# A change to a kernel

A Trainium2 kernel in raw Bass. Each change is traced through the code before it is run; then its result is given, and at the end why.

## The inputs

From the reference program:

~~~python
D_MODEL = 1024
BATCH = 1
SEQ = 1024
DEPTH = 1
DEC_BATCH = 8
DEC_SEQ = 16
PAST_LEN = 256
CHUNK = 64
MIX_WIDTH = D_MODEL
POOL_WIDTH = MIX_WIDTH // 2
POOL_GROUPS = 4
POOL_GROUP_DIM = POOL_WIDTH // POOL_GROUPS
POOL_WINDOWS = (2, 4, 8, 16)
POOL_HIST = max(POOL_WINDOWS) - 1
GMLP_WIDTH = MIX_WIDTH - POOL_WIDTH
GMLP_HEADS = 4
GMLP_HEAD_DIM = GMLP_WIDTH // GMLP_HEADS
GMLP_CHUNK = 128
PEER_HEADS = 8
PEER_NKEYS = 128
PEER_EXPERTS = PEER_NKEYS * PEER_NKEYS
PEER_TOPK = 16
PEER_DKEY = 256
PEER_DHALF = PEER_DKEY // 2
PEER_BLOCK = 256
N_MOD = 6
EPS = 1e-6
kernel_name = "hybrid_pool_gmlp_peer_stream_step"
_drawn_inputs = setup_inputs
def setup_inputs(seed: int = 0) -> dict:
    key = jax.random.key(seed)
    ks = jax.random.split(key, 24)
    f32 = jnp.float32
    nrm = lambda k, shape, s: (jax.random.normal(k, shape, f32) * s).astype(f32)
    D = D_MODEL
    return {
        "x_prompt": nrm(ks[0], (BATCH, SEQ, D), 1.0),
        "x_sample": nrm(ks[1], (DEC_BATCH, DEC_SEQ, D), 1.0),
        "cache_pool": nrm(ks[2], (DEPTH, DEC_BATCH, POOL_HIST, POOL_WIDTH), 1.0),
        "c_prompt": nrm(ks[3], (BATCH, D), 1.0),
        "c_sample": nrm(ks[4], (DEC_BATCH, D), 1.0),
        "w_ada": nrm(ks[5], (DEPTH, D, N_MOD * D), 0.5 * D ** -0.5),
        "b_ada": nrm(ks[6], (DEPTH, N_MOD * D), 0.01),
        "g_norm1": 1.0 + nrm(ks[7], (DEPTH, D), 0.02),
        "w_in": nrm(ks[8], (DEPTH, D, POOL_WIDTH + 2 * GMLP_WIDTH), D ** -0.5),
        "pool_w": nrm(ks[9], (DEPTH, POOL_GROUPS, POOL_GROUP_DIM, POOL_GROUP_DIM), POOL_GROUP_DIM ** -0.5),
        "pool_scale": 1.0 + nrm(ks[10], (DEPTH, POOL_WIDTH), 0.02),
        "gmlp_norm_g": 1.0 + nrm(ks[11], (DEPTH, GMLP_WIDTH), 0.02),
        "gmlp_ws": nrm(ks[12], (DEPTH, GMLP_HEADS, GMLP_CHUNK, GMLP_CHUNK), GMLP_CHUNK ** -0.5),
        "gmlp_bs": nrm(ks[13], (DEPTH, GMLP_HEADS, GMLP_CHUNK), 0.02),
        "w_out": nrm(ks[14], (DEPTH, MIX_WIDTH, D), MIX_WIDTH ** -0.5),
        "g_norm2": 1.0 + nrm(ks[15], (DEPTH, D), 0.02),
        "peer_wq": nrm(ks[16], (DEPTH, D, PEER_HEADS * PEER_DKEY), D ** -0.5),
        "peer_keys": nrm(ks[17], (DEPTH, PEER_HEADS, 2, PEER_NKEYS, PEER_DHALF), PEER_DHALF ** -0.5),
        "peer_u": nrm(ks[18], (DEPTH, PEER_EXPERTS, D), D ** -0.5),
        "peer_v": nrm(ks[19], (DEPTH, PEER_EXPERTS, D), PEER_HEADS ** -0.5),
        "g_final": 1.0 + nrm(ks[20], (D,), 0.02),
    }
def setup_inputs(seed=0):
    import zlib
    import numpy as np
    out = dict(_drawn_inputs(seed))
    spreads = {}
    factors = {'b_ada': 4.083,
     'g_norm1': 2.884,
     'pool_scale': 8.0,
     'gmlp_norm_g': 7.663,
     'gmlp_bs': 22.408,
     'g_norm2': 24.644,
     'g_final': 8.916}
    for name, (base, spread) in spreads.items():
        noise = np.random.default_rng([zlib.crc32(name.encode()), seed]).standard_normal(out[name].shape)
        drawn = base * np.exp(spread * noise) if base else spread * noise
        out[name] = __import__('jax').numpy.asarray(drawn.astype(out[name].dtype))
    for name, factor in factors.items():
        out[name] = (out[name] * factor).astype(out[name].dtype)
    return out
~~~

## The kernel

This version passes the check below. Parts that the changes do not touch are left out, as marked.

~~~python
import concourse.bass as bass
from concourse import mybir
from contextlib import ExitStack
F32 = mybir.dt.float32
F32R = mybir.dt.float32r
BF16 = mybir.dt.bfloat16
U32 = mybir.dt.uint32
ALU = mybir.AluOpType
ACT = mybir.ActivationFunctionType
AX = mybir.AxisListType
P = 128
D = 1024
KD = D // P
HALF = 512
PROMPT_TILES = 8
TILES = 9
PICKED = 4
MIXED = PICKED - 1
DENSE = TILES - PICKED
# ... lines 20 to 22 left out
GROUPS = 4
HEADS = 8
TOPK = 16
NKEYS = 128
# ... lines 27 to 33 stand in the diff
SHIFT1, SCALE1, GATE1, SHIFT2, SCALE2, GATE2 = range(MODS)
SHARED = KD * ZW
WQ_SHARED = SHARED // (KD * HALF)
class Order:
# ... lines 38 to 54 left out
def query_weights(shared, b):
    return shared[:, b * KD * HALF:(b + 1) * KD * HALF].rearrange("p (k n) -> p k n", k=KD)
# ... lines 57 to 68 left out
def modulation(nc, ctx, c_prompt, c_sample, w_ada, b_ada, g1, g2, ident_in, w_in, shared, mod_rows):
    S = sems(nc, "mod", "c_in ident bias norm_g silu cT_ps cT w0 w1 w2 rows_ps rows scaled stored w_in")
    NC = 1 + STREAMS
    CHUNKS = MODS * D // HALF
    w_in_sb = input_weights(shared)
    with ExitStack() as mem:
# ... lines 75 to 80 left out
        w = [sbuf(nc, mem, f"w_ada{s}", [P, KD, HALF]) for s in range(3)]
        rows = sbuf(nc, mem, "mod_rows_sb", [NC, MODS, D])
        cT_ps = psum(nc, mem, "cT_ps", [P, KD, 16])
        rows_ps = [psum(nc, mem, f"rows_ps{s}", [NC, HALF]) for s in range(2)]
# ... lines 85 to 88 left out
        def _(sp):
# ... lines 90 to 92 left out
            for c in range(CHUNKS):
                if c >= 3:
                    sp.wait_ge(S.rows_ps, c - 2)
                sp.dma_start(w[c % 3][:, :, :], w_view[:, :, c * HALF:(c + 1) * HALF]).then_inc(w_loaded[c % 3], 16)
# ... lines 97 to 105 left out
        def _(act):
            act.wait_ge(S.c_in, 32)
            nc.scalar.activation(c_silu[:, :], c_rows[:, :], ACT.Silu).then_inc(S.silu, 1)
            for m in range(MODS):
                if m in (SCALE1, SCALE2):
                    act.wait_ge(S.scaled, 2 * (m // 3) + 2)
# ... lines 112 to 116 left out
        def _(dve):
# ... lines 118 to 121 left out
            for c in range(CHUNKS):
                m, half = c // 2, slice(c % 2 * HALF, (c % 2 + 1) * HALF)
                dve.wait_ge(S.rows_ps, c + 1)
                nc.vector.tensor_tensor(rows[:, m, half], rows_ps[c % 2][:, :], bias[:, c * HALF:(c + 1) * HALF],
                                        ALU.add).then_inc(S.rows, 1)
                if m in (SCALE1, SCALE2):
                    dve.wait_ge(S.rows, c + 1)
                    nc.vector.scalar_tensor_tensor(out=rows[:, m, half], in0=rows[:, m, half], scalar=1.0,
                                                   in1=norm_g[:, m // 3, half], op0=ALU.add, op1=ALU.mult)\
                        .then_inc(S.scaled, 1)
# ... lines 132 to 147 left out
class Tile:
    def __init__(self, j, offset=0):
# ... lines 150 to 154 left out
        self.first = known and self.n == 0
        self.last = self.sample = known and self.n == TILES - 1
    def after(self, k):
        return Tile(self.j, self.offset + k)
def mixing(nc, ctx, x_prompt, x_sample, cache_pool, pool_w, pool_scale, gmlp_g, gmlp_ws, gmlp_bs, w_out, wq,
           ident_in, bands_in, shared, mod_rows, x1_rows, h2_rows, h2T_tiles, pool_prompt_out, pool_sample_out,
           v_sample_out):
    S = sems(nc, "mix", "passed consts early mods_in mods_sample w_out_in x0 x1 r0 r1 ws_ps ws_sb wm bs_rep zero "
                             "sumsq mean rstd h_scaled h hT_ps hT z_ps zp zu zv v_squared v_summed vmean vrstd "
                             "v_scaled vn diff diffT pool pool_mixed gmlp_ps s_biased gmlp_mixed mix mix_read "
                             "x1_ready sumsq2 mean2 rstd2 h2_scaled h2 h2T_ps h2T x1_out0 x1_out1 h2_out h2T_out outs wq")
    x_loaded, r_loaded = [S.x0, S.x1], [S.r0, S.r1]
    w_in_sb = input_weights(shared)
    x1_stored = [S.x1_out0, S.x1_out1]
    with ExitStack() as mem:
# ... lines 170 to 174 left out
        hist = sbuf(nc, mem, "hist", [STREAMS * HIST, HALF])
        pool_w_sb = sbuf(nc, mem, "pool_w_sb", [P, GROUPS, P])
        pool_scale_sb = sbuf(nc, mem, "pool_scale_sb", [P, GROUPS])
        gmlp_g_sb = sbuf(nc, mem, "gmlp_g_sb", [P, HALF])
# ... lines 179 to 185 left out
        sumsq = sbuf(nc, mem, "sumsq", [P, 1])
# ... lines 187 to 193 left out
        p = [sbuf(nc, mem, f"p{s}", [P, HALF]) for s in range(2)]
# ... lines 195 to 202 left out
        x1 = [sbuf(nc, mem, f"x1_in{s}", [P, D]) for s in range(2)]
        gated = sbuf(nc, mem, "gated_mix", [P, D])
# ... lines 205 to 207 left out
        z_ps = psum(nc, mem, "z_ps", [P, 3, HALF])
        mix_ps = psum(nc, mem, "mix_ps", [P, 2, HALF])
# ... lines 210 to 215 left out
        def periods(eng, period):
# ... lines 217 to 221 left out
            for t in range(6, TILES):
                period(Tile(3, t - 6))
        @block.sync
        def _(sp):
# ... lines 226 to 232 left out
            def load_residual(t):
                wait(sp, x1_stored[t.s], t.half * 16)
                sp.dma_start(x1[t.s][:, :], src(t)).then_inc(r_loaded[t.s], 16)
# ... lines 236 to 241 left out
            for b in range(STREAMS):
                span = slice(b * STEP, (b + 1) * STEP)
# ... lines 244 to 258 left out
            sp.dma_start(x1[0][:, :], src(Tile(0))).then_inc(r_loaded[0], 16)
            sp.dma_start(x1[1][:, :], src(Tile(0, 1))).then_inc(r_loaded[1], 16)
# ... lines 261 to 264 left out
            def period(t):
                if not (t.last or t.after(1).last):
                    load_x(t.after(2))
                if not (t.first or t.last):
                    load_residual(t.after(1))
            periods(sp, period)
            sp.wait_ge(S.zp, TILES)
# ... lines 272 to 274 left out
            sp.wait_ge(S.z_ps, TILES * 3)
            for b in range(WQ_SHARED):
                sp.dma_start(query_weights(shared, b),
                             wq[:, b * HALF:(b + 1) * HALF].rearrange("(k p) n -> p k n", p=P)).then_inc(S.wq, 16)
            sp.wait_ge(S.vn, TILES)
# ... lines 280 to 284 left out
        def _(pool):
# ... lines 286 to 288 left out
            def root(t):
                pool.wait_ge(S.mean, t.n + 1)
                pool.tensor_tensor(rstd[:, :], mean[:, :], power[:, 0:1], ALU.pow).then_inc(S.rstd, 1)
# ... lines 292 to 294 left out
            def store_x1(t):
                pool.wait_ge(S.h2, t.n + 1)
                pool.sem_inc(S.passed, 1)
                pool.dma_start(x1_rows[bass.ds(t.n, 1), :, :].rearrange("a p d -> p (a d)"), x1[t.s][:, :])\
# ... lines 299 to 311 left out
            def period(t):
                if not t.first:
                    root_x1(t.after(-1))
                if not (t.last or t.after(1).last):
                    root(t.after(2))
                if not t.first:
# ... lines 318 to 322 left out
            root(Tile(0))
# ... lines 324 to 326 left out
            root(Tile(0, 1))
            head_roots(Tile(0))
            periods(pool, period)
            root_x1(Tile(0, TILES - 1))
            store_x1(Tile(0, TILES - 1))
            store_h2(Tile(0, TILES - 1))
            store_h2T(Tile(0, TILES - 1))
            pool.wait_ge(S.x1_out0, 16 * 5)
            pool.wait_ge(S.x1_out1, 16 * 4)
            pool.wait_ge(S.h2_out, 16 * TILES)
            pool.wait_ge(S.h2T_out, 16 * TILES)
        @block.scalar
        def _(act):
            def square_x(t):
                act.wait_ge(x_loaded[t.s], (t.half + 1) * 16)
                wait(act, S.mean, t.n)
                nc.scalar.activation(squares[:, :], x[t.s][:, :], ACT.Square, accum_out=sumsq[:, :])\
                    .then_inc(S.sumsq, 1)
            def square_x1(t):
                act.wait_ge(S.x1_ready, t.n + 1)
                wait(act, S.mean2, t.n)
                nc.scalar.activation(squares2[:, :], x1[t.s][:, :], ACT.Square, accum_out=sumsq2[:, :])\
                    .then_inc(S.sumsq2, 1)
            def copy_hT(t):
                act.wait_ge(S.hT_ps, t.n + 1)
                wait(act, S.z_ps, t.n * 3)
                for half in (slice(0, 4), slice(4, 8)):
                    nc.scalar.activation(hT[:, half, :], t_ps[:, half, :], ACT.Copy).then_inc(S.hT, 1)
            def copy_h2T(t):
                act.wait_ge(S.h2T_ps, t.n + 1)
                wait(act, S.h2T_out, t.n * 16)
                for half in (slice(0, 4), slice(4, 8)):
# ... lines 359 to 371 left out
            def period(t):
                if not t.last:
                    copy_hT(t.after(1))
                if not t.first:
# ... lines 376 to 383 left out
                if not t.first:
# ... lines 385 to 394 left out
            square_x1(Tile(0, TILES - 1))
            copy_h2T(Tile(0, TILES - 1))
        @block.vector
        def _(dve):
            def norm_x(t):
                kind = int(t.sample)
                dve.wait_ge(S.sumsq, t.n + 1)
                nc.vector.tensor_scalar(mean[:, :], sumsq[:, :], 1.0 / D, EPS, ALU.mult, ALU.add).then_inc(S.mean, 1)
                dve.wait_ge(S.rstd, t.n + 1)
                wait(dve, S.hT_ps, t.n)
                nc.vector.scalar_tensor_tensor(out=h[:, :], in0=x[t.s][:, :], scalar=rstd[:, :],
                                               in1=mods[:, kind, SCALE1, :], op0=ALU.mult, op1=ALU.mult)\
                    .then_inc(S.h_scaled, 1)
                dve.wait_ge(S.h_scaled, t.n + 1)
                nc.vector.tensor_tensor(h[:, :], h[:, :], mods[:, kind, SHIFT1, :], ALU.add).then_inc(S.h, 1)
            def mean_x1(t):
                dve.wait_ge(S.sumsq2, t.n + 1)
                nc.vector.tensor_scalar(mean2[:, :], sumsq2[:, :], 1.0 / D, EPS, ALU.mult, ALU.add)\
                    .then_inc(S.mean2, 1)
            def norm_x1(t):
# ... lines 415 to 422 left out
                nc.vector.tensor_tensor(h2[:, :], h2[:, :], mods[:, kind, SHIFT2, :], ALU.add).then_inc(S.h2, 1)
            def norm_v(t):
                dve.wait_ge(S.zv, t.n + 1)
                nc.vector.tensor_tensor(vsq[:, :, :], v[:, :, :], v[:, :, :], ALU.mult).then_inc(S.v_squared, 1)
                dve.wait_ge(S.v_squared, t.n + 1)
                nc.vector.tensor_reduce(vsum[:, :], vsq[:, :, :], AX.X, ALU.add).then_inc(S.v_summed, 1)
                dve.wait_ge(S.v_summed, t.n + 1)
                nc.vector.tensor_scalar(vsum[:, :], vsum[:, :], 1.0 / P, EPS, ALU.mult, ALU.add).then_inc(S.vmean, 1)
                dve.wait_ge(S.vrstd, t.n + 1)
                nc.vector.tensor_tensor(v[:, :, :], v[:, :, :], vrstd[:, :].rearrange("p (g c) -> p g c", c=1)
                                        .to_broadcast([P, GROUPS, P]), ALU.mult).then_inc(S.v_scaled, 1)
# ... lines 434 to 437 left out
            def mix_gmlp(t):
# ... lines 439 to 443 left out
                nc.vector.tensor_tensor(mixT[:, 4:8, :], uT[:, :, :], sT[:, :, :], ALU.mult).then_inc(S.gmlp_mixed, 1)
# ... lines 445 to 449 left out
            def add_mix(t):
                dve.wait_ge(S.mix, t.n + 1)
                nc.vector.tensor_tensor(gated[:, :], mix_ps[:, :, :].rearrange("p a n -> p (a n)"),
                                        mods[:, int(t.sample), GATE1, :], ALU.mult).then_inc(S.mix_read, 1)
                dve.wait_ge(S.mix_read, t.n + 1)
                dve.wait_ge(r_loaded[t.s], (t.half + 1) * 16)
                nc.vector.tensor_tensor(x1[t.s][:, :], x1[t.s][:, :], gated[:, :], ALU.add).then_inc(S.x1_ready, 1)
# ... lines 457 to 490 left out
        def _(pe):
# ... lines 492 to 542 left out
            def transpose_h2(t):
                pe.wait_ge(S.h2, t.n + 1)
                if t.last or t.after(1).last:
                    pe.wait_ge(S.hT, TILES * 2)
# ... lines 547 to 590 left out
def routing(nc, ctx, wq, keys, u_table, v_table, ident_in, shared, h2_rows, h2T_tiles, gate_blocks, picks):
    S = sems(nc, "route", "passed consts wq experts_in iota h2 keys_ps keysT q_ps q qT_ps qT scores "
                               "scores_used shifted exp gate_ready keyed slotsT_ps slotsT left_hot left "
                               "right_hot right place_ps placed out0 out1 best_key key_wide first_keyed dve expert picked row_in used "
                               "u0 u1 u2 u3 u4 u5 u6 u7")
# ... lines 596 to 599 left out
    with ExitStack() as mem:
# ... lines 601 to 621 left out
        total = sbuf(nc, mem, "total", [P, HEADS])
# ... lines 623 to 665 left out
        def _(sp):
# ... lines 667 to 671 left out
            sp.dma_start(wq_sb[3], wq[:, 3 * HALF:4 * HALF].rearrange("(k p) n -> p k n", p=P)).then_inc(S.wq, 16)
# ... lines 673 to 685 left out
            sp.wait_ge(S.q_ps, TILES * 4)
# ... lines 687 to 689 left out
            for d in range(DENSE):
                sp.dma_start(ff[:, d, :], h2T_tiles[PICKED + d, :, :]).then_inc(S.experts_in, 16)
# ... lines 692 to 696 left out
        def _(pool):
# ... lines 698 to 708 left out
            def place(t):
                d = t - FIRST_DENSE
                pool.wait_ge(S.slotsT, t * 2 + 2)
                for b in range(BATCHES):
                    wait_for_placed(pool, d, b)
                    pool.wait_ge(S.right_hot, d * BATCHES + b + 1)
                    nc.gpsimd.tensor_tensor(
                        right[b % 2][:, :, :], right_hot[b % 2][:, :, :].rearrange("p i t -> p t i"),
                        gateT[:, b * BATCH:(b + 1) * BATCH].rearrange("p (t o) -> p t o", o=1)
                        .to_broadcast([P, BATCH, NKEYS]), ALU.mult).then_inc(S.right, 1)
# ... lines 719 to 723 left out
            for slot in range(DOTS_EARLY):
# ... lines 725 to 727 left out
        def _(act):
# ... lines 729 to 744 left out
            def take_index(t):
                act.wait_ge(S.slotsT_ps, t + 1)
                if ORDER[t] < MIXED:
# ... lines 748 to 810 left out
        def _(dve):
# ... lines 812 to 818 left out
            low, high = slice(0, 8), slice(8, 16)
            def two_lists(t, rows):
# ... lines 821 to 832 left out
                nc.vector.memset(total[:, :], 0.0).then_inc(S.scores_used, 1)
# ... lines 834 to 845 left out
            def best_pairs(t, rows):
                first, second = best4[:, :, 0, :], best4[:, :, 1, :]
                for at, a, nb in ((slice(0, NW), slice(0, WIDE), TOPK), (slice(NW, SUMS), slice(WIDE, TOPK), 4)):
                    na = a.stop - a.start
                    own.mark(nc.vector.tensor_tensor(
                        sums[:, :, at].rearrange("p h (a b) -> p h a b", a=na),
                        first[:, :, a].rearrange("p h (a o) -> p h a o", o=1).to_broadcast([P, HEADS, na, nb]),
                        second[:, :, 0:nb].rearrange("p h (o b) -> p h o b", o=1).to_broadcast([P, HEADS, na, nb]),
                        ALU.add))
# ... lines 855 to 874 left out
            def chosen_ranks(t, rows):
# ... lines 876 to 887 left out
                own.mark(nc.vector.tensor_tensor(
                    ranks[:, :], ranks[:, :], narrow[:, :, :].rearrange("p (o h) k -> p o h k", o=1)
                    .to_broadcast([P, 2, HEADS, TOPK]), ALU.mult))
                rows(12)
                own.settle()
                own.mark(nc.vector.tensor_tensor(ranks[:, :], ranks[:, :], digits[:, 0:2], ALU.add))
                rows(13)
                own.settle()
                own.mark(nc.vector.scalar_tensor_tensor(
                    out=rank[:, 0], in0=narrow[:, :, :], scalar=-float(NW // 4 - WIDE), in1=ranks[:, 0],
                    op0=ALU.mult, op1=ALU.add))
# ... lines 899 to 908 left out
                nc.vector.tensor_tensor(hit[:, 0:HEADS], hit[:, 0:HEADS], key_wide[:, :, :, :], ALU.mult)\
# ... lines 910 to 912 left out
                own.mark(nc.vector.tensor_tensor(hit[:, HEADS:HP], hit[:, HEADS:HP], key_wide[:, :, :, :], ALU.mult))
                dve.wait_ge(S.first_keyed, t + 1)
                own.settle()
                for n in (8, 4, 2):
                    own.then(nc.vector.tensor_tensor(hit[:, :, 0:n, :], hit[:, :, 0:n, :], hit[:, :, n:2 * n, :],
                                                     ALU.add))
                nc.vector.tensor_tensor(slots[:, 0:2, :, :].rearrange("p s h k -> p (s h) k"), hit[:, :, 0, :],
                                        hit[:, :, 1, :], ALU.add).then_inc(S.keyed, 1)
            def expert_ids(t):
                dve.wait_ge(S.keyed, t + 1)
                nc.vector.scalar_tensor_tensor(out=slots[:, 0, :, :], in0=slots[:, 0, :, :], scalar=float(NKEYS),
                                               in1=slots[:, 1, :, :], op0=ALU.mult, op1=ALU.add).then_inc(S.expert, 1)
# ... lines 925 to 927 left out
            def use(slot):
                dve.wait_ge(row_loaded[slot % 8], slot // 8 * 16 + 16)
                nc.vector.tensor_tensor_reduce(out=fetched[:, slot % 8, :], in0=fetched[:, slot % 8, :], in1=token_row,
                                               scale=1.0, scalar=0.0, op0=ALU.mult, op1=ALU.add,
                                               accum_out=acts[:, 0, slot:slot + 1]).then_inc(S.used, 1)
            def softmax(t):
                dve.wait_ge(S.exp, t + 1)
                own.then(nc.vector.tensor_reduce(total[:, :], soft[:, :, :], AX.X, ALU.add))
                own.then(nc.vector.reciprocal(total[:, :], total[:, :]))
                nc.vector.tensor_tensor(slots[:, 2, :, :], soft[:, :, :],
                                        total[:, :].rearrange("p (h o) -> p h o", o=1)
                                        .to_broadcast([P, HEADS, TOPK]), ALU.mult).then_inc(S.gate_ready, 1)
# ... lines 940 to 1060 left out
        whole = [[sbuf(nc, again, n.format("all"), [P, width])[:, :] for n in row] for row in names]
    rest = [[sbuf(nc, mem, n.format("lo"), [P, width], F32R)[:, :] for n in row] for row in names]
    return whole, rest
def experts(nc, ctx, u_table, v_table, g_final, ident_in, shared, mod_rows, x1_rows, h2_rows, sums_rows, gate_blocks,
# ... lines 1065 to 1071 stand in the diff
    EB = EXPERTS // P
    PAIRS = EB // 2
    TOKENS = DENSE * P
    GROUPS_A = 2
    GROUP = TOKENS // GROUPS_A
# ... lines 1077 to 1097 stand in the diff
        ident = sbuf(nc, mem, "ident_d", [P, P])
        h_hi = sbuf(nc, mem, "h_hi", [P, KD, TOKENS], F32R)
        h_lo = sbuf(nc, mem, "h_lo", [P, KD, TOKENS], F32R)
        uT_hi = [sbuf(nc, mem, f"uT_hi{s}", [P, KD, P], F32R) for s in range(2)]
# ... lines 1102 to 1112 left out
        sumsq = sbuf(nc, mem, "sumsq_d", [P, TILES])
        mean = sbuf(nc, mem, "mean_d", [P, TILES])
        rstd = sbuf(nc, mem, "rstd_d", [P, TILES])
        h_raw = [ff[:, t, :] for t in range(DENSE)]
        sums, added = quads[1][0], token_row
        x1 = [sums, quads[0][3], sums, quads[0][3], *rows, sums]
        g_last = quads[1][1]
        gate2 = [quads[1][2], quads[1][3]]
        def total(t):
            if t >= PICKED:
                return ff[:, t - PICKED, :]
            return added if t == MIXED else quads[0][t]
        u_loaded = [S.u0, S.u1]
        v_loaded = [[S.v00, S.v01], [S.v10, S.v11]]
        gates_loaded = [S.gates0, S.gates1]
# ... lines 1128 to 1134 stand in the diff
        mixed = [S.mixed0, S.mixed1]
        uT_ps = psum(nc, mem, "uT_ps", [P, KD, P])
        a_ps = [psum(nc, mem, f"a_ps{n}", [P, HALF]) for n in range(GROUPS_A)]
        y_ps = [psum(nc, mem, f"y_ps{n}", [P, HALF]) for n in range(RING)]
        picked_ps = [psum(nc, mem, f"picked_ps{n}", [P, HALF]) for n in range(2)]
        block = mem.enter_context(nc.Block())
        def pairs(eng, pair):
            bounds = (0, *range(MIX, MIX_END + 1, SEGMENT), PAIRS)
            for s, (first, end) in enumerate(zip(bounds, bounds[1:]), -1):
                pair(first, first % 2, s, opens=s)
                looped = (end - first - 1 - 2 * int(end == PAIRS)) // 2
                at = first + 1
# ... lines 1147 to 1153 left out
        def _(sp):
# ... lines 1155 to 1167 left out
            def store(t):
# ... lines 1169 to 1172 left out
                sp.dma_start(dst, total(t)).then_inc(S.stored, 16)
            def pair(c):
                parity = c % 2
                if c in SPANS[1:PICKED]:
                    t = SPANS.index(c)
                    sp.wait_ge(S.used, rows_before(c))
                    sp.dma_start(token_row, h2_rows[t, :, :]).then_inc(S.row_in, 16)
                if c + 1 < PAIRS:
                    load_u(c * 2 + 3, 1)
                if c > MIX and c <= MIX_END and (c - MIX) % SEGMENT == 0:
# ... lines 1183 to 1185 left out
                if c + 1 < PAIRS:
                    wait(sp, S.m, c * 2 * GROUPS_A)
                    load_gates(c + 1, 1 - parity)
                if c + 2 < PAIRS:
                    load_u(c * 2 + 4, 0)
                if c + 1 < PAIRS:
                    wait(sp, S.y_ps, c * OUTPUTS)
                    for j in range(2):
                        load_v(c + 1, 1 - parity, j)
            def load_x1(n):
                sp.dma_start(x1[n], x1_rows[n, :, :]).then_inc(x1_loaded[n], 16)
            def load_last():
                sp.wait_ge(mixed[0], MIXED_PAIRS)
                sp.wait_ge(mixed[1], MIXED_PAIRS)
                sp.dma_start(gate2[0], mod_rows[0, GATE2, :].partition_broadcast(P)).then_inc(S.gate2_0, 16)
                sp.dma_start(g_last, g_final.partition_broadcast(P)).then_inc(S.g_last, 16)
                for b in range(STREAMS):
                    sp.dma_start(gate2[1][b * STEP:(b + 1) * STEP, :],
                                 mod_rows[1 + b, GATE2, :].partition_broadcast(STEP)).then_inc(S.gate2_1, 16)
                load_x1(1)
                sp.wait_ge(S.sums_out, 16 * MIXED)
                for t in range(MIXED):
                    sp.dma_start(total(t), sums_rows[t, :, :]).then_inc(sums_in[t], 16)
                load_x1(0)
            load_gates(0, 0)
            load_u(2, 0)
            for j in range(2):
# ... lines 1213 to 1227 stand in the diff
            sp.wait_ge(S.sumsq, MIXED)
            load_x1(TILES - 1)
            for n in range(TILES):
                sp.wait_ge(S.final, n + 1)
                store(n)
            sp.wait_ge(S.stored, TILES * 16)
        @block.gpsimd
        def _(pool):
# ... lines 1236 to 1238 left out
            def fetch_row(n):
# ... lines 1240 to 1243 left out
                t, slot = min((n + DOTS_EARLY) // P, PICKED - 1), (n + DOTS_EARLY) % P
# ... lines 1245 to 1257 left out
            def fetch_half(c, half, rows):
                mixes = MIX <= c < MIX_END
                if mixes and c > MIX:
                    pool.wait_ge(mixed[half], c - MIX)
                for q, after in ((1, 0), (2, 1), (3, 2), (0, len(rows) - 3)):
                    if mixes:
                        fetch_v(c, half, q)
                    for n in rows[:after]:
                        fetch_row(n)
# ... lines 1267 to 1273 stand in the diff
                    pool.wait_ge(sums_in[n], 16)
                pool.tensor_tensor(total(n), total(n), gate2[int(n == TILES - 1)], ALU.mult).then_inc(S.weighted, 1)
            def root(n):
                pool.wait_ge(S.mean, n + 1)
                pool.tensor_tensor(rstd[:, n:n + 1], mean[:, n:n + 1], power[:, :], ALU.pow).then_inc(S.rstd, 1)
            for n in range(4):
                fetch_row(n)
            pool.wait_ge(S.h_lo, DENSE)
            pool.memset(ff[:, :, :], 0.0).then_inc(S.zero, 1)
# ... lines 1283 to 1308 stand in the diff
                nc.scalar.activation(h_hi[:, :, t * P:(t + 1) * P], h_raw[t].rearrange("p (k t) -> p k t", k=KD),
                                     ACT.Copy).then_inc(S.h_hi, 1)
            def uT(e, s):
                act.wait_ge(S.uT_ps, e + 2)
# ... lines 1313 to 1326 left out
            def take_sums(t):
                act.wait_ge(S.mixed1, (t + 1) * SEGMENT)
                for n in range(2):
# ... lines 1330 to 1336 stand in the diff
                t = (c - MIX) // SEGMENT
                if opens and t:
                    take_sums(t - 1)
                uT(c * 2 + 1, 1)
                if c > 1:
                    act.wait_ge(S.y_ps, (c - 1) * OUTPUTS)
                gelu(c, parity, 0, 0)
                if opens and t < MIXED:
                    act.wait_ge(S.turned, t + 1)
                    nc.scalar.activation(mT[:, :], picked_ps[0][:, 0:P], ACT.Gelu).then_inc(S.slot_act, 1)
                if c == SPANS[PICKED]:
                    act.wait_ge(S.used, DOTS)
                    nc.scalar.activation(acts[:, MIXED % 2, :], acts[:, MIXED % 2, :], ACT.Gelu).then_inc(S.slot_act, 1)
                gelu(c, parity, 0, 1)
                round_m(c, parity, 0)
                if c < PAIRS - 1:
                    uT(c * 2 + 2, 0)
                split_v(c, parity, 0)
                gelu(c, parity, 1, 0)
# ... lines 1356 to 1363 stand in the diff
                    .then_inc(S.uT_hi, 1)
            for t in range(DENSE):
# ... lines 1366 to 1372 stand in the diff
            dve.sem_inc(S.y_free, RING)
            def uT(e, s):
                for n in range(2):
                    dve.wait_ge(S.uT_hi, e * 2 + n + 1)
                    part = slice(n * 4, n * 4 + 4)
                    nc.vector.tensor_tensor(uT_lo[s][:, part, :], uT_ps[:, part, :], uT_hi[s][:, part, :].bitcast(F32),
                                            ALU.subtract).then_inc(S.uT_lo, 1)
            def weigh(c, j, n):
# ... lines 1381 to 1385 left out
                nc.vector.tensor_tensor(part, part, gates[c % 2][:, n * per:(n + 1) * per, j, :], ALU.mult)\
# ... lines 1387 to 1395 left out
            def collect(c, n):
                if c < 0:
                    return
                dve.wait_ge(S.y_ps, c * OUTPUTS + n + 1)
                part = ff[:, n // 2, (n % 2) * HALF:(n % 2 + 1) * HALF]
                nc.vector.tensor_tensor(part, part, y_ps[n % RING][:, :], ALU.add).then_inc(S.y_free, 1)
            def use(n):
# ... lines 1403 to 1405 left out
                t, slot = (n + DOTS_EARLY) // P, (n + DOTS_EARLY) % P
# ... lines 1407 to 1411 left out
                nc.vector.tensor_tensor_reduce(out=rows[n % 4], in0=rows[n % 4], in1=token_row,
                                               scale=1.0, scalar=0.0, op0=ALU.mult, op1=ALU.add,
                                               accum_out=acts[:, t % 2, slot:slot + 1]).then_inc(S.used, 1)
            def add_row(n):
                slot = n - DOTS
                weight = acts[:, MIXED % 2, slot:slot + 1]
                dve.wait_ge(row_loaded[n % 4], n // 4 * 16 + 16)
                if slot == 0:
                    dve.wait_ge(S.slot_act, PICKED)
                    nc.vector.tensor_tensor(acts[:, MIXED % 2, :], acts[:, MIXED % 2, :], gatesT[:, MIXED, :], ALU.mult)\
                        .then_inc(S.mT, 1)
                    dve.wait_ge(S.mT, PICKED)
                    nc.vector.tensor_scalar(added, rows[n % 4], weight, None, ALU.mult).then_inc(S.used, 1)
                else:
                    dve.wait_ge(S.used, n)
                    nc.vector.scalar_tensor_tensor(out=added, in0=rows[n % 4], scalar=weight, in1=added,
                                                   op0=ALU.mult, op1=ALU.add).then_inc(S.used, 1)
            def weigh_slots(t):
                dve.wait_ge(S.slot_act, t + 1)
                nc.vector.tensor_tensor(mT[:, :], mT[:, :], gatesT[:, t, :], ALU.mult).then_inc(S.mT, 1)
                dve.wait_ge(S.mT, t + 1)
            def spread_half(c, half):
# ... lines 1434 to 1439 left out
                nc.vector.scalar_tensor_tensor(
                    out=spread[:, half, :, :],
                    in0=column[:, :].rearrange("p (o k) -> p o k", o=1).to_broadcast([P, 4, 32]), scalar=float(at),
                    in1=mT[:, :].rearrange("p (q c) -> p q c", q=4)[:, :, at:at + 1].to_broadcast([P, 4, 32]),
                    op0=ALU.is_equal, op1=ALU.mult).then_inc(spread_done[half], 1)
            def pair(c):
# ... lines 1446 to 1457 stand in the diff
                collect(c - 1, 1)
                if opens:
                    weigh_slots((c - MIX) // SEGMENT)
                    spread_half(c, 0)
                elif not late:
                    uses(1)
                spread_half(c, 1)
                weigh(c, 0, 1)
                collect(c - 1, 2)
                collect(c - 1, 3)
# ... lines 1468 to 1501 stand in the diff
                nc.vector.tensor_tensor(total(n), total(n), x1[n], ALU.add).then_inc(S.summed, 1)
            def mean_of(n):
                dve.wait_ge(S.sumsq, n + 1)
                nc.vector.tensor_scalar(mean[:, n:n + 1], sumsq[:, n:n + 1], 1.0 / D, EPS, ALU.mult, ALU.add)\
                    .then_inc(S.mean, 1)
            def normed(n):
                if n == 0:
                    dve.wait_ge(S.g_last, 16)
                dve.wait_ge(S.rstd, n + 1)
                nc.vector.scalar_tensor_tensor(out=total(n), in0=total(n), scalar=rstd[:, n:n + 1], in1=g_last,
                                               op0=ALU.mult, op1=ALU.mult).then_inc(S.final, 1)
            uT(0, 0)
            for t in range(DENSE):
                dve.wait_ge(S.h_hi, t + 1)
                tok = slice(t * P, (t + 1) * P)
                nc.vector.tensor_tensor(h_lo[:, :, tok], h_raw[t].rearrange("p (k t) -> p k t", k=KD),
                                        h_hi[:, :, tok].bitcast(F32), ALU.subtract).then_inc(S.h_lo, 1)
            dve.wait_ge(S.column, 1)
            for c in range(PAIRS):
                if c == 1:
# ... lines 1522 to 1560 stand in the diff
            pe.sem_inc(S.uT_ps, 1)
            pe.wait_ge(S.consts, 16)
            def transpose_u(e, c, s):
                pe.wait_ge(u_loaded[s], c * 16 + 16)
# ... lines 1565 to 1568 left out
            def first_product(e, s, n):
# ... lines 1570 to 1574 left out
                tok = slice(n * GROUP, (n + 1) * GROUP)
# ... lines 1576 to 1580 left out
            def second_product(c, parity, outputs):
# ... lines 1582 to 1587 left out
                for n in outputs:
                    tok = slice(n // 2 * P, (n // 2 + 1) * P)
                    col = slice((n % 2) * HALF, (n % 2 + 1) * HALF)
                    pe.wait_ge(S.y_free, c * OUTPUTS + n + 1)
                    for j in range(2):
                        for m, (lhs, rhs) in enumerate(((m_lo, v_hi), (m_hi, v_lo), (m_hi, v_hi))):
                            last = nc.tensor.matmul(y_ps[n % RING][:, :], lhs[j][parity][:, tok],
                                                    rhs[j][parity][:, col],
                                                    start=j == 0 and m == 0, stop=j == 1 and m == 2)
                    last.then_inc(S.y_ps, 1)
            def turn_acts(t):
                pe.wait_ge(S.used, (t + 1) * P - DOTS_EARLY)
# ... lines 1600 to 1602 left out
            def mix_picked(c, half, opens, closes):
                pe.wait_ge(spread_done[half], c - (MIX - 1))
                pe.wait_ge(quad_loaded[half], (c - (MIX - 1)) * 64)
                for n in range(2):
                    for q in range(4):
                        last = nc.tensor.matmul(picked_ps[n][q * 32:(q + 1) * 32, :], spread[:, half, q, :],
                                                quads[half][q][:, n * HALF:(n + 1) * HALF],
                                                start=opens and half == 0, stop=closes and half == 1)
                last.then_inc(mixed[half], 1)
            def pair(c, parity, s, opens=None):
                final = isinstance(c, int) and c == PAIRS - 1
                flags = (opens is not None, isinstance(c, int) and (c + 1 - MIX) % SEGMENT == 0)
                mixes = 0 <= s < MIXED
# ... lines 1616 to 1634 left out
            pairs(pe, pair)
            second_product(PAIRS - 1, 1, range(OUTPUTS))
def program(nc, a, outs):
    y_prompt, y_sample, pool_prompt_out, pool_sample_out, v_sample_out = outs
    with ExitStack() as ctx:
        mod_rows = nc.dram_tensor("mod_rows", (1 + STREAMS, MODS, D), F32, kind="Internal").ap()
        x1_rows = nc.dram_tensor("x1_rows", (TILES, P, D), F32, kind="Internal").ap()
        h2T_tiles = nc.dram_tensor("h2T_tiles", (TILES, P, D), F32, kind="Internal").ap()
        h2_rows = nc.dram_tensor("h2_rows", (TILES, P, D), F32, kind="Internal").ap()
        sums_rows = nc.dram_tensor("sums_rows", (PICKED, P, D), F32, kind="Internal").ap()
# ... lines 1645 to 1653 left out
        picks = (sbuf(nc, ctx, "ids", [P, PICKED, P], U32), sbuf(nc, ctx, "idsT", [P, MIXED, P], U32),
                 sbuf(nc, ctx, "gatesT", [P, PICKED, P]), sbuf(nc, ctx, "acts", [P, 2, P]))
# ... lines 1656 to 1697 left out
~~~

## The check

Each version is built for the chip and then run in the instruction-level simulator with its race detector on. The run must end, and the outputs must be finite and agree with the reference within bounds. A version can fail by a data race, a semaphore race, a deadlock, NaN or inf, wrong values, a read of memory that it has not written, or a refusal by the build. The simulator fills memory that was never written with NaN and refuses most reads of bytes that still belong to an earlier tile. The race detector takes semaphore waits and drains, with what follows from them, as order. Queue order serves between TensorE's matmuls and transposes, except in the row-tile case below; on another engine it does not order a compute instruction's write after an earlier compute instruction's read, whatever the distance. It also counts as data races, when nothing orders them, two engines on one PSUM bank and 32-partition quadrant, reads included; two matmuls from different row tiles of one tiling mode into one bank and quadrant; and two Pool instructions in which different Q7 cores both read or both write the same 16 partitions, the cores being counted from each operand's start partition. A wait on an engine's compute instruction covers its earlier compute instructions. Most reads of SBUF or PSUM bytes last written under another tensor's name are refused, padding included.

## Change 1, to the kernel above

~~~diff
--- before.py
+++ after.py
@@ -27,7 +27,7 @@
 BLOCK = 64
 BLOCKS = DENSE * P // BLOCK
 BATCH = 8
-DOTS_EARLY = 64
+DOTS_EARLY = 32
 NEG = -3.0e38
 EPS = 1e-6
 MODS = 6
@@ -1065,7 +1065,7 @@
             picks, y_prompt, y_sample):
     S = sems(nc, "exp", "passed consts zero h_hi h_lo u0 u1 gates0 gates1 v00 v01 v10 v11 uT_ps uT_hi uT_lo act_ps gelu "
                              "m m_hi m_lo v_hi0 v_hi1 v_lo0 v_lo1 y_ps y_free g_last gate2_0 gate2_1 "
-                             "x1_0 x1_1 x1_2 x1_3 x1_4 x1_5 x1_6 x1_7 x1_8 weighted summed "
+                             "x1_0 x1_1 x1_2 x1_3 x1_4 x1_5 x1_6 x1_7 x1_8 weighted summed parted "
                              "sumsq mean rstd final stored column row_in row0 row1 row2 row3 used quad0 quad1 "
                              "turned slot_act mT spread0 spread1 mixed0 mixed1 sums sums_out sums0 sums1 sums2")
     EXPERTS = NKEYS * NKEYS
@@ -1077,21 +1077,22 @@
     OUTPUTS = 2 * DENSE
     RING = 2
     SEGMENT = 16
-    SPANS = (0, 7, 21, 35, 49, 63)
+    SPANS = (0, 10, 23, 36, 49, 63)
     DOTS = PICKED * P - DOTS_EARLY
     ROWS = DOTS + P
+    TURN = 7
     MIX = SPANS[1]
     MIX_END = MIX + MIXED * SEGMENT
     MIXED_PAIRS = MIXED * SEGMENT
     def rows_before(c):
         s = max(n for n in range(len(SPANS)) if SPANS[n] <= c)
-        start = max(s * P - DOTS_EARLY, 0)
+        first, pairs = SPANS[s], SPANS[min(s + 1, len(SPANS) - 1)] - SPANS[s]
         if c >= SPANS[-1]:
             return ROWS
-        count = P if s else P - DOTS_EARLY
-        return start + count * (c - SPANS[s]) // (SPANS[s + 1] - SPANS[s])
-    def within(n):
-        return min(max(n, 0), MIXED)
+        if s == 0:
+            return (P - DOTS_EARLY) * c // pairs
+        start = s * P - DOTS_EARLY
+        return start + (TURN + (P - TURN) * (c - first - 1) // (pairs - 1) if c > first else 0)
     with ExitStack() as mem:
         ff, u, token_row, rows = expert_memory(shared)
         ids, idsT, gatesT, acts = picks
@@ -1128,7 +1129,7 @@
         sums_in = [S.sums0, S.sums1, S.sums2]
         row_loaded = [S.row0, S.row1, S.row2, S.row3]
         x1_loaded = [S.x1_0, S.x1_1, S.x1_2, S.x1_3, S.x1_4, S.x1_5, S.x1_6, S.x1_7, S.x1_8]
-        LAST = MIX_END + 1
+        L = MIX_END
         quad_loaded = [S.quad0, S.quad1]
         v_hi_done, v_lo_done = [S.v_hi0, S.v_hi1], [S.v_lo0, S.v_lo1]
         spread_done = [S.spread0, S.spread1]
@@ -1213,15 +1214,12 @@
                 load_v(0, 0, j)
             for c in range(PAIRS):
                 pair(c)
-                if c == LAST:
+                if c == L:
                     load_last()
-                if LAST + 2 <= c < LAST + 4:
-                    n = c - LAST
-                    sp.wait_ge(S.sumsq, n - 1)
-                    load_x1(n)
-            for n in range(max(PAIRS - LAST, 2), 4):
-                sp.wait_ge(S.sumsq, n - 1)
-                load_x1(n)
+                if c == L + 2:
+                    for n in range(2, PICKED):
+                        sp.wait_ge(S.sumsq, n - 1)
+                        load_x1(n)
             sp.wait_ge(S.used, ROWS)
             for n in range(PICKED, TILES - 1):
                 load_x1(n)
@@ -1267,7 +1265,7 @@
                     rows = rows[after:]
             def gated(n):
                 if n >= PICKED:
-                    pool.wait_ge(S.y_free, RING + (PAIRS - 1) * OUTPUTS + (n - PICKED) * 2 + 2)
+                    pool.wait_ge(S.y_free, RING + (PAIRS - 2) * OUTPUTS + (n - PICKED) * 2 + 2)
                 elif n >= MIXED:
                     pool.wait_ge(S.used, ROWS)
                 else:
@@ -1283,26 +1281,28 @@
             for c in range(PAIRS - 1):
                 ahead = range(rows_before(c) + 4, rows_before(c + 1) + 4)
                 fetch_half(c, 1, ahead[:len(ahead) // 2])
-                fetch_half(c + 1, 0, ahead[len(ahead) // 2:])
-                if c == LAST + 1:
+                if c == L + 1:
                     pool.wait_ge(S.gate2_0, 16)
                     pool.wait_ge(S.zero, 2)
-                if LAST < c <= LAST + MIXED:
-                    gated(c - LAST - 1)
-                if LAST + 2 < c <= LAST + 2 + MIXED:
-                    root(c - LAST - 3)
-            for n in range(within(PAIRS - 2 - LAST), MIXED):
-                gated(n)
-            for n in range(within(PAIRS - 4 - LAST), MIXED):
-                root(n)
+                    gated(0)
+                if c == L + 2:
+                    gated(2)
+                if c == L + 3:
+                    root(0)
+                    root(1)
+                if c == L + 4:
+                    root(2)
+                fetch_half(c + 1, 0, ahead[len(ahead) // 2:])
+                if c == L + 1:
+                    gated(1)
             gated(MIXED)
             pool.wait_ge(S.gate2_1, 16 * STREAMS)
+            gated(PICKED)
             root(MIXED)
-            gated(PICKED)
             for n in range(PICKED + 1, TILES):
                 gated(n)
-                root(n - 1)
-            root(TILES - 1)
+            for n in range(PICKED, TILES):
+                root(n)
         @block.scalar
         def _(act):
             def split_h(t):
@@ -1330,7 +1330,10 @@
                     nc.scalar.activation(sums[:, n * HALF:(n + 1) * HALF], picked_ps[n][:, :], ACT.Copy)\
                         .then_inc(S.sums, 1)
             def square(n):
-                act.wait_ge(S.summed, n + 1)
+                if n < PICKED:
+                    act.wait_ge(S.summed, n + 1)
+                else:
+                    act.wait_ge(S.parted, (n - PICKED) * 2 + 2)
                 nc.scalar.activation(x1[n], total(n), ACT.Square, accum_out=sumsq[:, n:n + 1]).then_inc(S.sumsq, 1)
             def pair(c):
                 parity, opens = c % 2, MIX <= c <= MIX_END and (c - MIX) % SEGMENT == 0
@@ -1356,8 +1359,13 @@
                 split_v(c, parity, 1)
                 gelu(c, parity, 1, 1)
                 round_m(c, parity, 1)
-                if LAST + 1 < c <= LAST + 1 + MIXED:
-                    square(c - LAST - 2)
+                if c == L + 2:
+                    square(0)
+                    square(1)
+                if c == L + 3:
+                    square(2)
+                if c == L + 5:
+                    square(MIXED)
             act.wait_ge(S.uT_ps, 2)
             for n in range(2):
                 nc.scalar.activation(uT_hi[0][:, n * 4:n * 4 + 4, :], uT_ps[:, n * 4:n * 4 + 4, :], ACT.Copy)\
@@ -1366,7 +1374,7 @@
                 split_h(t)
             for c in range(PAIRS):
                 pair(c)
-            for n in range(within(PAIRS - 2 - LAST), TILES):
+            for n in range(PICKED, TILES):
                 square(n)
         @block.vector
         def _(dve):
@@ -1446,12 +1454,17 @@
                 opens = MIX <= c < MIX_END and (c - MIX) % SEGMENT == 0
                 closes = (c + 1 - MIX) % SEGMENT == 0
                 todo = list(range(rows_before(c), rows_before(c + 1)))
-                late = c in SPANS[1:]
+                late = c in SPANS[1:-1]
                 def uses(count):
                     for n in todo[:count]:
                         use(n)
                     del todo[:count]
                 uT(c * 2 + 1, 1)
+                if c == L + 3:
+                    mean_of(0)
+                    mean_of(1)
+                if c == L + 4:
+                    mean_of(2)
                 uses(0 if late else 2)
                 weigh(c, 0, 0)
                 collect(c - 1, 0)
@@ -1468,34 +1481,40 @@
                 rest(c, 0)
                 uses(1)
                 collect(c - 1, 4)
-                if late:
-                    uses(1)
                 collect(c - 1, 5)
                 if c + 1 < PAIRS:
                     uT(c * 2 + 2, 0)
                 uses(2)
-                if late:
-                    uses(1)
                 weigh(c, 1, 0)
                 collect(c - 1, 6)
-                uses(len(todo) - 2)
-                if LAST + 2 < c <= LAST + 2 + MIXED:
-                    mean_of(c - LAST - 3)
+                uses(max(len(todo) - 2, 0))
+                if c == L + 2:
+                    add_x1(0)
+                if c == L + 3:
+                    add_x1(2)
+                if c == L + 4:
+                    normed(0)
+                if c == L + 5:
+                    normed(2)
+                    add_x1(MIXED)
                 collect(c - 1, 7)
                 split_v(c, 0)
                 uses(1)
                 weigh(c, 1, 1)
+                if c == PAIRS - 1:
+                    add_x1(PICKED)
+                    add_x1(PICKED + 1)
                 collect(c - 1, 8)
                 collect(c - 1, 9)
-                uses(1)
                 split_v(c, 1)
                 rest(c, 1)
+                uses(1)
                 if not closes:
                     spread_half(c + 1, 0)
-                if LAST + 1 < c <= LAST + 1 + MIXED:
-                    add_x1(c - LAST - 2)
-                if LAST + 3 < c <= LAST + 3 + MIXED:
-                    normed(c - LAST - 4)
+                if c == L + 2:
+                    add_x1(1)
+                if c == L + 4:
+                    normed(1)
             def add_x1(n):
                 dve.wait_ge(S.weighted, n + 1)
                 dve.wait_ge(x1_loaded[n], 16)
@@ -1522,39 +1541,52 @@
                     dve.wait_ge(S.zero, 2)
                 pair(c)
             last = PAIRS - 1
-            for n in range(within(PAIRS - 2 - LAST), MIXED):
-                add_x1(n)
-            for n in range(within(PAIRS - 3 - LAST), MIXED):
-                mean_of(n)
-            for n in range(within(PAIRS - 4 - LAST), MIXED):
-                normed(n)
-            collect(last, 0)
-            collect(last, 1)
-            add_x1(MIXED)
-            collect(last, 2)
-            collect(last, 3)
+            def scaled(n):
+                t = PICKED + n // 2
+                cols = slice(n % 2 * HALF, (n % 2 + 1) * HALF)
+                dve.wait_ge(S.y_ps, last * OUTPUTS + n + 1)
+                nc.vector.tensor_tensor(x1[t][:, cols], y_ps[n % RING][:, :], gate2[int(t == TILES - 1)][:, cols],
+                                        ALU.mult).then_inc(S.y_free, 1)
+            def parted(n):
+                t = PICKED + n // 2
+                cols = slice(n % 2 * HALF, (n % 2 + 1) * HALF)
+                dve.wait_ge(S.y_free, RING + last * OUTPUTS + n + 1)
+                nc.vector.tensor_tensor(total(t)[:, cols], total(t)[:, cols], x1[t][:, cols], ALU.add)\
+                    .then_inc(S.parted, 1)
             mean_of(MIXED)
-            add_x1(PICKED)
-            collect(last, 4)
-            collect(last, 5)
+            add_x1(PICKED + 2)
+            scaled(0)
+            add_x1(PICKED + 3)
+            scaled(1)
+            parted(0)
+            parted(1)
+            scaled(2)
+            add_x1(PICKED + 4)
+            scaled(3)
+            parted(2)
+            parted(3)
+            mean_of(PICKED)
+            scaled(4)
             normed(MIXED)
-            mean_of(PICKED)
-            add_x1(PICKED + 1)
-            collect(last, 6)
-            collect(last, 7)
+            scaled(5)
+            parted(4)
+            parted(5)
+            mean_of(PICKED + 1)
+            scaled(6)
             normed(PICKED)
-            mean_of(PICKED + 1)
-            add_x1(PICKED + 2)
-            collect(last, 8)
-            collect(last, 9)
+            scaled(7)
+            parted(6)
+            parted(7)
+            mean_of(PICKED + 2)
+            scaled(8)
             normed(PICKED + 1)
-            mean_of(PICKED + 2)
-            add_x1(PICKED + 3)
+            scaled(9)
+            parted(8)
+            parted(9)
+            mean_of(PICKED + 3)
             normed(PICKED + 2)
-            mean_of(PICKED + 3)
-            add_x1(PICKED + 4)
+            mean_of(PICKED + 4)
             normed(PICKED + 3)
-            mean_of(PICKED + 4)
             normed(PICKED + 4)
         @block.tensor
         def _(pe):
~~~

### Trace

1. The hunks, in order.
 - `DOTS_EARLY` goes from 64 to 32: it alters the row counts of `routing` and `experts`, and `acts` slots.
 - A semaphore `parted` is added.
 - `SPANS`, `TURN`, `rows_before`: `MIX` and the schedule of row fetches and uses over pairs. `within` goes.
 - `LAST` (`MIX_END + 1`) becomes `L` (`MIX_END`).
 - SP: `load_last` after pair L; `load_x1(2)` and `load_x1(3)` after pair L+2, into `sums` and `quads[0][3]`.
 - Pool: `gated` waits for one pair less of `y_free`; `gated` and `root` calls are placed anew in the loop and after it.
 - ACT: `square` waits on `parted` for n >= 4; squares 0 to 3 move into pairs.
 - DVE pair: `mean_of`, `add_x1`, `normed` and `uses` are placed anew, with `add_x1(4)` and `add_x1(5)` in pair 63.
 - DVE tail: `collect(last, n)` is replaced by `scaled` (PSUM times gate into `x1[t]`) and `parted` (sum into `total(t)`).

2. Numbers. EXPERTS = 16384, EB = 128, PAIRS = 64, OUTPUTS = 10, PICKED = 4, MIXED = 3. MIX = 10, MIX_END = L = 58, DOTS = 480, ROWS = 608. So L+5 = 63 is the last pair. `rows_before(0)` = 0, `(9)` = 86, `(10)` = 96, `(11)` = 96+7 = 103, `(23)` = 224, `(36)` = 352, `(49)` = 480, `(62)` = 480+7+121*12//13 = 598, `(63)` = 608. At c = 63 the return comes before any division by `pairs` = 0. The counts rise and end at ROWS.

3. Do the uses in a DVE pair cover `todo`? In pair 62 there are ten: 2, 1, 1, 2, then `max(4 - 2, 0)` = 2, then 1 and 1. In pair 10 there are seven: 0, none at the opening, 1, 2, then 2, then 1, 1. All are consumed, in order.

4. Do the turns match? `turn_acts(t)` waits for `(t + 1) * P - DOTS_EARLY` = 96, 224, 352, at openings 10, 26, 42. The uses of those tokens end before pairs 10, 23, 36. `acts[:, t % 2]` is rewritten for t = 2 from pair 23, after t = 0 was turned at 10, and for t = 3 from pair 36, after t = 1 was turned at 26. At pair 49 ACT waits for DOTS = 480, which equals `rows_before(49)`. The PE segments (0,10), (10,26), (26,42), (42,58), (58,64) keep the same s values; the body of the loop in `pairs` is left out. The spread of the early dots in `routing` is partly left out as well.

5. Is `load_last` too early at pair 58? It waits for both `mixed` at 48 before it writes quads, and for `sums_out` at 48 before `total(t)` and `x1[0]` (which is `sums`) are loaded. Pair 58 of SP has already issued the loads for pair 59, so this wait does not starve the engines. It closes on `sp.wait_ge(S.sums_out, 16 * MIXED)`.

6. SP after pair 60 waits for `sumsq` 1 and 2. ACT runs `square(0)` and `square(1)` at the end of its pair 60, waiting for `summed` 1 and 2. DVE pair 60 runs `add_x1(0)` and `add_x1(1)`, which need `weighted` 1 and 2. Pool gives both in iteration 59, `gated(1)` after the rows that need only DVE pair 59. The loads for pair 61 were issued in SP pair 60. So no cycle here. `x1[2]` overwrites `sums` only after `square(0)` wrote it, by the `sumsq` wait.

7. Pairs 61 and 62. DVE pair 61: `mean_of(0)`, `mean_of(1)` need `sumsq` 2 (ACT pair 60), then `add_x1(2)` needs `weighted` 3 (Pool iteration 60). Pool iteration 61: `root(0)`, `root(1)` need `mean` 2. DVE pair 62: `mean_of(2)` needs `sumsq` 3 from ACT pair 61; Pool iteration 62 runs `root(2)` at `mean` 3. `normed(0)` and `normed(1)` need `rstd` 1 and 2. These close.

8. Pair 63 on DVE. `mean` stands at 3 and `weighted` at 3 when Pool leaves its loop (c runs 0 to 62). Pool then executes, in order:
 - `gated(MIXED)`: waits `used` >= 608, met after DVE pair 62; `weighted` = 4.
 - `gate2_1` >= 128, met by `load_last`.
 - `gated(PICKED)`: `y_free` >= 2 + 62*10 + 2 = 624, met after `collect(62, 1)` early in DVE pair 63; `weighted` = 5.
 - `root(MIXED)`: `pool.wait_ge(S.mean, n + 1)`, that is `mean` >= 4.
 - only then `for n in range(PICKED + 1, TILES): gated(n)`, whose first increment makes `weighted` 6.

9. DVE in pair 63: `add_x1(MIXED)` needs `weighted` 4 and passes. After `weigh(c, 1, 1)` come `add_x1(PICKED)` (n = 4, `weighted` >= 5, passes) and `add_x1(PICKED + 1)`, whose first line `dve.wait_ge(S.weighted, n + 1)` with n = 5 asks for 6.

10. Can `mean` reach 4 without DVE passing that wait? The calls before it are `mean_of(0)`, `mean_of(1)`, `mean_of(2)`: three increments. The fourth is `mean_of(MIXED)`, the first call after the loop `for c in range(PAIRS)`, so it stands behind `add_x1(5)` in the DVE stream. Pool waits for `mean` 4 before it can give `weighted` 6, and DVE waits for `weighted` 6 before it can give `mean` 4. Each engine runs its own stream, and a wait there holds everything behind it, so no schedule breaks the cycle. In the old order DVE ran `mean_of(MIXED)` before `add_x1(PICKED)`, and the `add_x1(5)` after it could wait safely.

11. Could the x1 rows be what DVE waits on instead? `x1[5]` is `rows[1]`, loaded by SP after `used` 608; that arrives. So the cycle alone holds DVE. The `square(MIXED)` of ACT in pair 63 needs `summed` 4, which is given, but its `sumsq` 4 is consumed only by the unreached `mean_of(MIXED)`.

12. The tail, briefly. `scaled(n)` writes `x1[t]` halves after `add_x1(t)` read them on the same engine, with no DVE wait on `summed` printed between them: `scaled(0)` rewrites part of `x1[4]`. `scaled(0)` does come after `mean_of(MIXED)`, whose `sumsq` wait covers `summed` only up to 4. This would be a question of its own for a data race, but it lies after the loop, behind the wait of step 9, and is never reached.

13. Weighing. Nothing printed before pair 63 races: the new loads into quads and `sums` are ordered by `mixed`, `sums_out` and `sumsq`. The cycle between `root(MIXED)` on Pool and `add_x1(PICKED + 1)` on DVE is certain on every schedule and comes before the doubtful tail. The forecast is a hang in pair 63.

Verdict before the run: it deadlocks (chance of passing: 3 in 100).

### Result

The version deadlocked.

~~~text
DeadlockException: Deadlock detected!
simulate(): machine quiescent with 25 timeline(s) still parked — deadlock:
  core 0 I-11437: parked on SemWait { wait: SyncWait { sync_type: semaphore, id: 187, ant_name: Some("exp_mean"), wait_mode: sem_ge_imm, wait_value: Some(4), wait_reg: None }, receive_overhead_ns: 35 }
  core 0 I-13085: parked on SemWait { wait: SyncWait { sync_type: semaphore, id: 185, ant_name: Some("exp_parted"), wait_mode: sem_ge_imm, wait_value: Some(2), wait_reg: None }, receive_overhead_ns: 8 }
[cut]
~~~

## Trying a fix

Steps 8 to 10 found it. `exp_mean` at 4 is Pool's wait in `root(MIXED)`; `exp_parted` at 2 is ACT's tail, a follower. The rest of the message is cut. `gated(PICKED + 1)` must precede that root: its `y_free` 626 comes from `collect(62, 3)`, before `add_x1(5)`.

~~~diff
--- before.py
+++ after.py
@@ -1299,6 +1299,7 @@
             pool.wait_ge(S.gate2_1, 16 * STREAMS)
             gated(PICKED)
+            gated(PICKED + 1)
             root(MIXED)
-            for n in range(PICKED + 1, TILES):
+            for n in range(PICKED + 2, TILES):
                 gated(n)
             for n in range(PICKED, TILES):
~~~

`weighted` reaches 6 before Pool asks for `mean` 4, so DVE leaves pair 63. The later gates need at most `y_free` 632, from `collect(62, 9)`. The tail now runs for the first time: `scaled(n)` overwrites `x1[t]` after `add_x1(t)`, yet its `y_ps` wait follows PE's `y_free` wait, which covers that read: `collect(62, 8)` for `scaled(0)`, `scaled(2)` for `scaled(4)`. Left-out lines and the new early-dot count remain the risk. Chance of passing: 88 in 100.

The patched version passed the check.

The run confirms that the order closes and that the tail ends without a race; the patched version was not run on a chip. The patch cures the fault. It gives up the early place of `root(MIXED)`, now behind one more gate. "must precede that root" is too strong: `add_x1(PICKED + 1)` placed after `mean_of(MIXED)` on DVE would also break the cycle, at the cost of a moved addition.

## Why change 1 failed

The deciding rule comes from the code: an engine's stream stops at its wait, so an increment that stands behind the wait cannot help to meet it. Before the change `mean_of(MIXED)` preceded `add_x1(PICKED)` and all later additions on DVE, which protected these lines. A chip would hang too, since the hang page of the Trainium skill lists unsatisfiable semaphore waits as a cause (not run).

The trace in hindsight. The forecast of a hang in pair 63 was right, and steps 8 to 10 decided it. Step 1 misstates one hunk: squares 0 to 2 already stood in pairs (58 to 60 of the old schedule), and only `square(MIXED)` moves in from the tail. The deciding steps do not rest on that.

Step 12's open doubt closes in the code, and the patched version ran through these lines without a race. `scaled(0)` waits for `y_ps` 631; that product waits for `y_free` 631, given by `collect(62, 8)`, which follows `add_x1(PICKED)` on DVE. So the read of `x1[4]` is ordered before the rewrite.

Steps 4 and 8 rest partly on left-out lines, among them the loop body of `pairs` and the value of `STREAMS`.

To carry over. When a change moves an operation of one engine earlier in its stream, list which increments it waits for, and check that the other engine gives them before any wait that depends, directly or through further engines, on something that the moved operation now precedes.
